# A change to a kernel

A Trainium2 kernel in raw Bass. Each change is traced through the code before it is run; then its result is given, and at the end why.

## The inputs

From the reference program:

~~~python
D_MODEL = 1024
BATCH = 1
SEQ = 1024
DEPTH = 1
ATT_HEADS = 16
ATT_HEAD_DIM = 64
KV_LATENT = 128
IDX_HEADS = 8
IDX_DIM = 64
TOPK_MAX = 256
Q_BLOCK = 128
REL_BUCKETS = 32
REL_MAX_DIST = 128
SSM_INNER = 2 * D_MODEL
SSM_HEAD_DIM = 64
SSM_HEADS = SSM_INNER // SSM_HEAD_DIM
SSM_GROUPS = 4
SSM_HEADS_PER_GROUP = SSM_HEADS // SSM_GROUPS
SSM_STATE = 128
SSM_CONV = 4
SSM_CHUNK = 128
SSM_XBC = SSM_INNER + 2 * SSM_GROUPS * SSM_STATE
FFN_DIM = 2816
FFN_CONV = 3
EPS = 1e-6
IN_SPLITS = (
    ATT_HEADS * ATT_HEAD_DIM,
    KV_LATENT,
    IDX_HEADS * IDX_DIM,
    IDX_DIM,
    IDX_HEADS,
    SSM_INNER,
    SSM_XBC,
    SSM_HEADS,
    D_MODEL,
    D_MODEL,
)
IN_COLS = sum(IN_SPLITS)
MEM_TOKENS = 256
ROPE_THETA = 10000.0
RMS_EPS = 1e-6
NEG_INF = -1e30
MLA_HEADS = 8
Q_LORA = 256
KV_LORA = 128
MLA_NOPE = 64
MLA_ROPE = 32
MLA_QK = MLA_NOPE + MLA_ROPE
MLA_V = 64
MLA_W = MLA_HEADS * MLA_V
DIFF_HEADS = 4
DIFF_D = 32
DIFF_V = 2 * DIFF_D
MEM_HEADS = 4
def setup_inputs(seed=0):
    out = dict(first_inputs(seed))
    for name, value in second_inputs(seed + 1).items():
        if name != "x":
            out[name + "_2"] = value
    return out
def setup_inputs(seed=0):
    import zlib
    import numpy as np
    out = dict(_drawn_inputs(seed))
    spreads = {}
    factors = {'kv_norm': 5.002,
     'conv_ssm_b': 6.474,
     'conv_ffn_b': 7.479,
     'norm_g_2': 8.0,
     'mla_q_norm_g_2': 8.0,
     'mla_kv_norm_g_2': 8.0,
     'mla_qn_g_2': 8.0,
     'mla_kn_g_2': 8.0,
     'diff_qn_g_2': 8.0,
     'diff_kn_g_2': 8.0,
     'diff_lambda_2': 3.97,
     'diff_subln_g_2': 8.0,
     'mem_norm_g_2': 8.0,
     'mem_qn_g_2': 8.0,
     'mem_kn_g_2': 8.0}
    for name, (base, spread) in spreads.items():
        noise = np.random.default_rng([zlib.crc32(name.encode()), seed]).standard_normal(out[name].shape)
        drawn = base * np.exp(spread * noise) if base else spread * noise
        out[name] = __import__('jax').numpy.asarray(drawn.astype(out[name].dtype))
    for name, factor in factors.items():
        out[name] = (out[name] * factor).astype(out[name].dtype)
    return out
~~~

## The kernel

This version passes the check below. Parts that the changes do not touch are left out, as marked.

~~~python
import math
from contextlib import ExitStack
import numpy as np
import concourse.bass as bass
from concourse import mybir
F32 = mybir.dt.float32
BF16 = mybir.dt.bfloat16
I32 = mybir.dt.int32
F32R = mybir.dt.float32r
ALU = mybir.AluOpType
ACT = mybir.ActivationFunctionType
AX = mybir.AxisListType
P = 128
S = 1024
D = 1024
TT = S // P
KT = D // P
# ... lines 18 to 22 left out
INNER = 2048
SSMH = 32
GROUPS = 4
HPG = SSMH // GROUPS
# ... lines 27 to 29 left out
XT = (INNER + 2 * GROUPS * 128) // P
# ... lines 31 to 33 left out
MEMT = 256
MLAH, NOPE, ROPE, MQK = 8, 64, 32, 96
DH, DD = 8, 32
# ... lines 37 to 52 left out
def hybrid_two_blocks(nc, t):
    ctx = ExitStack()
    with ctx:
        def sb(name, shape, dt=F32):
            return ctx.enter_context(nc.sbuf_tensor(name, shape, dt))
        def sem(name):
            return ctx.enter_context(nc.semaphore(name))
        arena_at = -(-nc.sbuf_base // 32) * 32
        arena = sb("arena", [P, 49 * Kf])
# ... lines 62 to 67 left out
        def at(off, *shape):
            o, n = int(off * Kf), int(np.prod(shape))
            v = arena[:, o:o + n]
            if len(shape) == 2:
                v = v.rearrange("p (a b) -> p a b", b=shape[1])
            if len(shape) == 3:
                v = v.rearrange("p (a b c) -> p a b c", b=shape[1], c=shape[2])
            return v
        ident = sb("ident", [P, P])
        tri = sb("tri", [P, P])
        after = sb("after", [P, P])
        ones = sb("ones", [P, P])
        strip = sb("strip", [P, S], BF16)
        decay_out = sb("decay_out", [P, 2, 2 * SSMH])
        future = decay_out[:, :, :].rearrange("p a b -> p (a b)")
        cols = sb("cols", [P, 4, P])
        rows = sb("rows", [P, 544])
        dtbuf = sb("dtbuf", [P, TT, 2, SSMH])
        dt, adt = dtbuf[:, :, 0, :], dtbuf[:, :, 1, :]
        cosb = dtbuf[:, :, 0, 0:16]
        sinb = dtbuf[:, :, 0, 16:32]
        stat = sb("stat", [P, 256])
        neghalf = sb("neghalf", [P, 1])
        negmax = sb("negmax", [P, 4])
        rsum = sb("rsum", [P, 8])
        rinv = sb("rinv", [P, 8])
        lam = sb("lam", [P, 8])
        r_dtb, r_alog, r_dskip = rows[:, 0:32], rows[:, 32:64], rows[:, 64:96]
        r_qn, r_kn = rows[:, 96:192], rows[:, 192:288]
        r_dqn, r_dkn, r_sub = rows[:, 288:320], rows[:, 320:352], rows[:, 352:416]
        r_mqn, r_mkn = rows[:, 416:480], rows[:, 480:544]
        ROWS = [("dt_bias", r_dtb), ("a_log", r_alog), ("d_skip", r_dskip),
                ("mla_qn_g_2", r_qn), ("mla_kn_g_2", r_kn), ("diff_qn_g_2", r_dqn),
# ... lines 101 to 123 left out
        tile_of, before = {}, {}
        def bank(name, n=1):
            b = turn[0] if turn[0] + n <= 8 else 0
            turn[0] = (b + n) % 8
            before[name] = owner[b:b + n]
            used[b] += 1
            owner[b:b + n] = [(b, used[b])] * n
            tile_of[name] = (b, used[b], n)
            return psum_of(name)
        def psum_of(name):
            b, _, n = tile_of[name]
            return psum[:, b, :] if n == 1 else psum[:, b:b + n, :].rearrange("p a b -> p (a b)")
        def full(name):
            return filled[tile_of[name][0]]
        def completed(name):
            return filled[tile_of[name][0]], tile_of[name][1]
        def empty(name):
            return evacuated[tile_of[name][0]]
        def written(name):
            return evacuated[tile_of[name][0]], tile_of[name][1] + 1
        def vacated(name, k=0):
            b, count = before[name][k]
            return evacuated[b], count + 1
# ... lines 147 to 182 left out
        def w_cols(name, w, k0, kn, lo, n, gate=0, split=False):
            weight(name, [(kn, n, 0, n, w[:, k0:k0 + kn, lo:lo + n])], gate, split)
        def w_wide(name, w, kn, lo, n, gate=0, split=False):
# ... lines 186 to 205 left out
        for half in range(2):
# ... lines 207 to 221 left out
        for c, (lo, n) in enumerate(IN2):
# ... lines 223 to 230 left out
        squared = sem("squared")
# ... lines 232 to 245 left out
        dt_steps = sem("dt_steps")
        z_in = [sem(f"z_in{i}") for i in range(2)]
        step_made = sem("step_made")
        decayed = sem("decayed")
# ... lines 250 to 255 stand in the diff
        x_again = sem("x_again")
        gate_out = [sem(f"gate_out{i}") for i in range(2)]
        gate_in = sem("gate_in")
        merged_ready = sem("merged_ready")
# ... lines 260 to 268 left out
        pos_in = sem("pos_in")
        dn_spent = sem("dn_spent")
        angle = sem("angle")
        trig = sem("trig")
# ... lines 273 to 278 stand in the diff
        lam_steps = sem("lam_steps")
        hT = at(0, KT, S)
        x_tok = at(8, TT, D)
        hs = at(16, 2, D)
# ... lines 283 to 316 left out
        yb = [at(4 + 2 * n, INNER) for n in range(2)]
        state = at(8, INNER)
        zc = [at(10 + 2 * n, INNER) for n in range(2)]
# ... lines 320 to 324 left out
        yoff = at(45, 512)
# ... lines 326 to 332 left out
        x1, x1E = at(0, TT, D), at(16, TT, D)
        hsE, junkE = at(24, 2, D), at(40, D)
        h2T = at(8, KT, S)
        h2hi, h2lo = [[rounded(off + k) for k in range(KT)] for off in (0, 8)]
        accF = [at(38 + n, S) for n in range(2)]
        actT = at(16, FT, S)
        act_parts = [[[rounded(off + n) for n in range(2)] for off in offs]
                     for offs in ((12, 14), (8, 38))]
        memx, memT, memkv, kmT = at(8, 2, D), at(10, KT, MEMT), at(40, 2, 512), at(11.25, 2, MEMT)
        nfb = at(12, D)
        h3T = at(16, KT, S)
        h3hi, h3lo = [[rounded(off + k) for k in range(KT)] for off in (0, 16)]
        hs3, junkG = at(38, 2, D), at(24, D)
        pA, pB, pZ = at(8, TT, 416), at(24, TT, 1024), at(32, TT, 1024)
        trigT = [at(13 + 0.125 * n, TT, 16) for n in range(5)]
        invf, posf, pos_i = at(13.75, 16), at(13.8125, TT), at(13.875, TT).bitcast(I32)
        lamv = at(14, 4, 32)
        dsq = at(14.5, 768)
        vM = at(12, TT, 512)
# ... lines 352 to 358 stand in the diff
        y2hi, y2lo = [[rounded(off + k) for k in range(KT)] for off in (8, 0)]
        def rings_of(g):
            return A1 if g < N1 else A2
        stat_col, stat_n, stat_at = {}, {}, {}
        squared_n = {}
# ... lines 364 to 369 left out
        for c in range(TT):
            chain(("ssd", c), 16 + 4 * c, 4)
# ... lines 372 to 392 left out
        squared_n = {name: n + 1 for n, name in enumerate(sq_order)}
# ... lines 394 to 403 left out
        def stat_of(name, k=None):
            col, width = stat_at[name]
            return stat[:, col:col + width] if k is None else stat[:, col + k:col + k + 1]
        def rooted(name):
            return rstd_ready, stat_n[name]
        def bc(ap, n, axis=2):
            shape = list(ap.shape)
            return ap.unsqueeze(axis).broadcast_to(shape[:axis] + [n] + shape[axis:])
        block = ctx.enter_context(nc.Block())
        def chunks(n):
            return [(lo, min(n, lo + 512)) for lo in range(0, n, 512)]
# ... lines 415 to 417 left out
        for i in range(TT):
            for h in range(HEADS):
                r, j = 64 * (h % 2), h // 2
                units1.append(unit(
                    "a", i, i + 1, qT[r:r + 64, j, i * P:(i + 1) * P],
                    lambda lo, hi, r=r, j=j: kT[r:r + 64, j, lo:hi],
# ... lines 424 to 426 left out
        for i in range(TT):
            for h in range(MLAH):
                units2.append(unit(
                    "m", i, i + 1, qTm[0:MQK, h, i * P:(i + 1) * P],
                    lambda lo, hi, h=h: kTm[0:MQK, h, lo:hi],
                    lambda b, h=h: vM[:, b, h * 64:h * 64 + 64], h=h, mask=strip[:, (7 - i) * P:S]))
        for i in range(TT):
            for m in range(2 * DH // 2):
                r, j = 32 * (m % 4), m // 4
                units2.append(unit(
                    "d", i, i + 1, pB[r:r + 32, i, j * P:(j + 1) * P],
                    lambda lo, hi, r=r, j=j: pB[r:r + 32, lo // P:hi // P, 256 + j * P:256 + (j + 1) * P],
                    lambda b, m=m: pB[:, b, 512 + 64 * (m // 2):576 + 64 * (m // 2)], h=m,
                    mask=strip[:, (7 - i) * P:S]))
        for i in range(TT):
            for h in range(MEMH):
                r, j = 64 * (h % 2), h // 2
                units2.append(unit(
                    "e", i, 2, pB[r:r + 64, i, 768 + j * P:768 + (j + 1) * P],
                    lambda lo, hi, r=r, j=j: kmT[r:r + 64, j, lo:hi],
# ... lines 447 to 454 left out
        def _(pe):
            def mm(out, lhsT, rhs, start=True, stop=True):
                return pe.matmul(out, lhsT, rhs, start=start, stop=stop)
            def tr(out, src):
                n = src.shape[0]
                return pe.transpose(out, src, ident[0:n, 0:n])
# ... lines 461 to 516 left out
            def token_rows_parts(name, n, kn, xhigh, xlow, key=None):
# ... lines 518 to 520 left out
                for k in range(kn):
# ... lines 522 to 526 left out
                    for tt in range(TT):
                        here = slice(tt * P, (tt + 1) * P)
# ... lines 529 to 664 left out
            def ssd_front(c):
                here = slice(c * P, (c + 1) * P)
# ... lines 667 to 678 left out
            def ssd_tail(n):
                c, g = n // GROUPS, n % GROUPS
                here = slice(c * P, (c + 1) * P)
# ... lines 682 to 684 left out
                for h in range(HPG):
                    lo = (HPG * g + h) * 64
# ... lines 687 to 698 left out
            NG = TT * GROUPS
            for n in range(NG + 4):
# ... lines 701 to 713 left out
                if n >= 4 and (n - 4) % GROUPS == 3:
                    cc = (n - 4) // GROUPS
# ... lines 716 to 740 left out
            def memory():
                norm_tiles("mx", hs3, 2 * TT, range(2))
                for tt in range(2):
                    for half in range(2):
                        pe.wait_ge(*written(("mx", tt, half)))
# ... lines 746 to 748 left out
                for tt in range(2):
                    out = bank(("mem", tt))
                    pe.wait_ge(*vacated(("mem", tt)))
                    for k in range(KT):
                        last = mm(out, memT[:, k, tt * P:(tt + 1) * P], ws[k // 2][:, k % 2, :], k == 0, k == KT - 1)
                    last.then_inc(full(("mem", tt)), 1)
# ... lines 755 to 758 left out
            for c in range(2):
                outs = [bank(("dn", c, tt)) for tt in range(TT)]
                for tt in range(TT):
                    pe.wait_ge(*vacated(("dn", c, tt)))
                for k in range(FT):
# ... lines 764 to 768 left out
                    for tt in range(TT):
                        here = slice(tt * P, (tt + 1) * P)
                        last = three(outs[tt], ah[:, here], al[:, here], wh[:, k % 2, :], wl[:, k % 2, :],
                                     k == 0, k == FT - 1)
                        if k == FT - 1:
                            last.then_inc(full(("dn", c, tt)), 1)
# ... lines 775 to 783 left out
            for tt in range(TT):
                for half in range(2):
                    pe.wait_ge(*written(("h3", tt, half)))
            for c, (lo, n) in enumerate(IN2):
# ... lines 788 to 794 left out
            for k in range(3):
                for half in range(2):
                    four(("cqT", k, half), [pA[:, 4 * half + n, k * P:(k + 1) * P] for n in range(4)])
            pe.wait_ge(w_small_in, 32)
# ... lines 799 to 828 stand in the diff
            end_phase(pe)
            pe.wait_ge(phase_done, 4 * 10)
            for tt in range(TT):
                for half in range(2):
                    four(("yT2", tt, half), [pZ[:, tt, (4 * half + n) * P:(4 * half + n + 1) * P] for n in range(4)])
            for tt in range(TT):
                for half in range(2):
                    pe.wait_ge(*written(("yT2", tt, half)))
# ... lines 837 to 839 left out
        def _(sp):
# ... lines 841 to 852 left out
            for name, dst in ROWS:
                src = t[name]
                n = src.shape[-1]
                sp.dma_start(dst, bass.AP(src.tensor, src.offset, [[0, P], [1, n]])).then_inc(rows_in, 16)
            def relative_bias():
                sp.wait_ge(*written("bias"))
# ... lines 859 to 863 left out
            def gate_rows():
                sp.wait_ge(phase_done, 4 * 3)
                for c in range(TT):
                    if c >= 2:
                        sp.wait_ge(gated, c - 1)
                    sp.dma_start(zc[c % 2], z_d[c * P:(c + 1) * P, :]).then_inc(z_in[c % 2], 16)
# ... lines 870 to 878 left out
            def mla_weights():
                sp.wait_ge(phase_done, 4 * 8)
                sp.dma_start(wuq, kp(t["w_uq_2"][0])).then_inc(w_small_in, 16)
                sp.dma_start(wukv, t["w_ukv_2"][0]).then_inc(w_small_in, 16)
            ahead = {"w_uk": relative_bias, ("x", 0): tokens_again, ("so", 0, 0): gate_rows,
                     ("so", 1, 4): branch_inputs, (("o", 1), 0): residual, (("o2", 0), 0): mla_weights}
            for n, (name, slot, earlier, pieces, gate) in enumerate(order):
# ... lines 886 to 891 left out
                for dst, src in pieces:
                    sp.dma_start(dst, src).then_inc(wslot_in[slot], 16)
                if n == len(order) - 1:
                    sp.dma_start(xo.rearrange("p a n -> p (a n)"), x3_d).then_inc(back_in[3], 16)
            for tt in range(TT):
                sp.wait_ge(*written(("o2", 1, tt)))
# ... lines 898 to 900 left out
        def _(pool):
# ... lines 902 to 925 left out
            pool.affine_select(out=after[:, :], in_=after[:, :], compare_op=ALU.is_gt, fill=0.0, base=0,
# ... lines 927 to 929 left out
            pool.affine_select(out=future, in_=future, compare_op=ALU.is_ge, fill=LOW, base=0,
# ... lines 931 to 939 left out
            end_phase(pool)
            pool.wait_ge(phase_done, 4 * 2)
            split_weights(*[("x", j) for j in range(XT)])
# ... lines 943 to 949 stand in the diff
                        pool.wait_ge(*completed(("sg", (n - 2) // GROUPS, (n - 2) % GROUPS)))
# ... lines 951 to 956 stand in the diff
            pool.wait_ge(phase_done, 4 * 4)
            split_weights(*[("so", half, j) for half in range(2) for j in range(KT)])
            split_weights(*[("ao", j) for j in range(KT)])
# ... lines 960 to 1002 left out
        def _(act):
            def copy(out, name, src=None, func=ACT.Copy, scale=1.0):
                act.wait_ge(*completed(name))
                src = psum_of(name) if src is None else src
                act.activation(out, src, func, scale=scale).then_inc(empty(name), 1)
            def high_part(out, src):
                return act.activation(out, src, ACT.Copy).then_inc(high_made, 1)
            def square_sum(name, src, junk, k=None):
                act.drain()
                ins = act.activation(junk, src, ACT.Square, accum_out=stat_of(name, k))
# ... lines 1013 to 1091 left out
            def attend(units, base):
                n = len(units)
                for s in range(n + 3):
                    if s < n:
                        u, g = units[s], base + s
                        scores_ring, probs_ring, _ = rings_of(g)
                        act.wait_ge(*written(("S", g)))
# ... lines 1099 to 1104 left out
                    if 0 <= s - 3 and units[s - 3]["ph"] == "a" and units[s - 3]["h"] == HEADS - 1:
# ... lines 1106 to 1109 left out
                        act.wait_ge(*written(("aT", i, 1)))
# ... lines 1111 to 1127 left out
            for j in range(XT):
                act.wait_ge(*written(("xc", j)))
# ... lines 1130 to 1132 left out
            NG = TT * GROUPS
            for n in range(NG + 4):
                c, g = n // GROUPS, n % GROUPS
                if n < NG:
                    if g == 0:
                        copy(btok[c % 2], ("bt", c))
                        if c >= 3:
                            act.wait_ge(*written(("yo", c - 2, GROUPS - 1)))
                        if c >= 2:
                            act.wait_ge(*written(("st", c - 2, GROUPS - 1)))
                        copy(decay_out[:, c % 2, :], ("ea", c), psum_of(("ea", c))[:, 0:2 * SSMH], ACT.Exp)
                    if n >= 2:
                        act.wait_ge(*completed(("yd", (n - 2) // GROUPS, (n - 2) % GROUPS)))
                    copy(mix[n % 2], ("sg", c, g), func=ACT.Exp)
                if n >= 5 and (n - 5) % GROUPS == 0:
                    cc = (n - 5) // GROUPS
                    act.wait_ge(gated, cc + 1)
# ... lines 1150 to 1155 stand in the diff
                        act.wait_ge(*completed(("yt", cc, q)))
                        src = psum_of(("yt", cc, q))
                        for m in range(4):
                            ins = act.activation(yT[:, 4 * q + m, cc * P:(cc + 1) * P], src[:, m * P:(m + 1) * P], ACT.Copy,
                                                 scale=cols[:, 1, 4 * q + m:4 * q + m + 1])
                        ins.then_inc(empty(("yt", cc, q)), 1)
# ... lines 1162 to 1168 left out
            for j in range(KT):
                copy(mergedT[:, j, :], ("so", 0, j))
# ... lines 1171 to 1182 left out
            for n in range(TT + 1):
                if n < TT:
                    act.wait_ge(*written(("o", 1, n)))
                    square_sum(("h2", n), x1E[:, n, :], junkE).then_inc(squared, 1)
                    act.dma_start(x1_d[:, n * D:(n + 1) * D], x1E[:, n, :]).then_inc(x1_out, 16)
# ... lines 1188 to 1194 left out
            for j in range(FT):
                act.wait_ge(*written(("ug", j)))
# ... lines 1197 to 1200 left out
            act.dma_start(memx, t["mem_2"][0].rearrange("(a p) n -> p a n", p=P)).then_inc(mem_in, 16)
            act.dma_start(x1.rearrange("p a n -> p (a n)"), x1_d).then_inc(back_in[2], 16)
            for k in range(FT):
# ... lines 1204 to 1206 left out
                if k == 3:
                    act.wait_ge(mem_in, 16)
                    for tt in range(2):
                        square_sum(("mem", tt), memx[:, tt, :], hs3[:, tt, :]).then_inc(squared, 1)
# ... lines 1211 to 1216 left out
            act.dma_start(nfb, bass.AP(nf.tensor, nf.offset, [[0, P], [1, D]])).then_inc(nf_in, 16)
# ... lines 1218 to 1231 left out
            for n in range(TT + 3):
                if n < TT:
                    act.wait_ge(*written(("dn", 1, n)))
                    square_sum(("x3", n), x1[:, n, :], junkG).then_inc(squared, 1)
                if 2 <= n < TT + 2:
                    act.wait_ge(resid, n - 1)
                    act.dma_start(x3_d[:, (n - 2) * D:(n - 1) * D], x1[:, n - 2, :]).then_inc(x3_out, 16)
                    square_sum(("h3", n - 2), x1[:, n - 2, :], junkG).then_inc(squared, 1)
# ... lines 1240 to 1245 left out
            act.wait_ge(*written(("h3", TT - 1, 1)))
            for k in range(KT):
                high_part(h3hi[k], h3T[:, k, :])
            for c in range(len(IN2)):
                for tt in range(TT):
# ... lines 1251 to 1253 left out
                    elif c < 3:
                        copy(pB[:, tt, 512 * (c - 1):512 * c], name)
                    else:
                        copy(pZ[:, tt, 512 * (c - 3):512 * (c - 2)], name, func=ACT.Silu)
                if c == 0:
                    act.wait_ge(angle, 1)
                    act.activation(trigT[3], trigT[1], ACT.Sin)
                    act.activation(trigT[4], trigT[1], ACT.Sin, scale=0.5)
                    act.activation(lam[:, 2:4], lam[:, 0:2], ACT.Exp).then_inc(trig, 1)
            for x in (0, 1, 2, 3, 6, 7):
                for half in range(2):
                    name = ("dT", x, half)
                    scale = -DD ** -0.5 if x < 2 else 1.0 if x < 4 else -64 ** -0.5
                    copy(pB[:, 4 * half:4 * half + 4, x * P:(x + 1) * P], name,
                         psum_of(name).rearrange("p (a b) -> p a b", b=P), scale=scale)
            end_phase(act)
            act.wait_ge(phase_done, 4 * 8)
            for k in range(3):
# ... lines 1272 to 1293 stand in the diff
            attend(units2, N1)
            end_phase(act)
            act.wait_ge(phase_done, 4 * 10)
            for tt in range(TT):
                for half in range(2):
                    name = ("yT2", tt, half)
                    copy(yT2[:, 4 * half:4 * half + 4, tt * P:(tt + 1) * P], name,
                         psum_of(name).rearrange("p (a b) -> p a b", b=P))
# ... lines 1302 to 1305 left out
        def _(dve):
            def tt_(out, a, b, op):
                return dve.tensor_tensor(out=out, in0=a, in1=b, op=op)
            def stt(out, a, scalar, b, op0, op1):
                return dve.scalar_tensor_tensor(out=out, in0=a, scalar=scalar, in1=b, op0=op0, op1=op1)
            def mean(name, n):
                v = stat_of(name)
                dve.tensor_scalar(v, v, 1.0 / n, EPS, ALU.mult, ALU.add).then_inc(mean_ready, 1)
            def heads(ap, n):
                return ap.rearrange("p (h c) -> p h c", h=n)
            def with_gain(key, dst, m, col, tiles):
                for tt in tiles:
                    for half in range(2):
                        dve.wait_ge(*completed((key, tt, half)))
                        src = psum_of((key, tt, half)).rearrange("p (a b) -> p a b", b=P)
                        g = cols[:, m, col + 4 * half:col + 4 * half + 4]
                        tt_(dst[:, 4 * half:4 * half + 4, tt * P:(tt + 1) * P], src, bc(g, P), ALU.mult).then_inc(empty((key, tt, half)), 1)
# ... lines 1323 to 1329 left out
            for m, r in enumerate(COL_ROWS):
                ins = dve.tensor_copy(cols[:, m, 0:r], src[:, m * P:m * P + r])
            ins.then_inc(empty("cols"), 1)
            dve.wait_ge(*completed("bias"))
            dve.tensor_copy(bias_row[0:HEADS, :], psum_of("bias")[0:HEADS, 0:384]).then_inc(empty("bias"), 1)
            dve.drain()
            for n in range(TT):
                dve.wait_ge(squared, squared_n[("x", n)])
                mean(("x", n), D)
            with_gain("hx", hT, 0, 120, range(TT))
            dve.wait_ge(*written(("c", TT - 1)))
# ... lines 1341 to 1413 left out
            def attend(units, base):
                n = len(units)
                for s in range(n + 3):
                    if s < n:
# ... lines 1418 to 1421 left out
                        if u["ph"] == "a":
                            lo = max(0, w - 256)
# ... lines 1424 to 1430 left out
                    if s >= 3:
# ... lines 1432 to 1439 left out
                        if u["ph"] == "a":
                            if h == 0 and i:
                                dve.wait_ge(*completed(("aT", i - 1, 1)))
                            ins = dve.tensor_scalar(att[:, 0, h * 64:h * 64 + 64], o, r, None, ALU.mult)
                        elif u["ph"] == "m":
                            z = pZ[:, i, h * 64:h * 64 + 64]
                            ins = stt(z, o, r, z, ALU.mult, ALU.mult)
                        elif u["ph"] == "e":
                            z = pZ[:, i, 768 + h * 64:832 + h * 64]
                            ins = stt(z, o, r, z, ALU.mult, ALU.mult)
                        else:
                            d = od[:, i, (h // 2) * 64:(h // 2) * 64 + 64]
                            if h % 2 == 0:
                                ins = dve.tensor_scalar(d, o, r, None, ALU.mult)
                            else:
                                tt_(r, r, lam[:, 4:5], ALU.mult)
                                dve.drain()
                                ins = stt(d, o, r, d, ALU.mult, ALU.add)
                        ins.then_inc(empty(("O", g)), 1)
# ... lines 1459 to 1463 left out
            for j in range(XT):
# ... lines 1465 to 1468 left out
                for m in (2, 1, 0):
                    dve.drain()
                    ins = stt(a[:, 3 - m:S], u[:, 0:S - 3 + m], cols[:, 0, m * XT + j:m * XT + j + 1], a[:, 3 - m:S],
                              ALU.mult, ALU.add)
                ins.then_inc(empty(("xc", j)), 1)
            end_phase(dve)
            dve.wait_ge(phase_done, 4 * 3)
            NG = TT * GROUPS
            tri4 = bc(tri[:, :], GROUPS, 1)
            def ssd_front(c):
                for g in range(GROUPS):
# ... lines 1480 to 1486 left out
                    tt_(heads(xdt[c % 2][:, span], HPG), src, bc(dt[:, c, hs_], 64), ALU.mult).then_inc(empty(("xt", c, g)), 1)
                dve.wait_ge(*completed(("cb", c)))
                tt_(heads(cbm[c % 2], GROUPS), heads(psum_of(("cb", c)), GROUPS), tri4, ALU.mult).then_inc(empty(("cb", c)), 1)
                dve.drain()
            def ssd_mix(n):
                c, g = n // GROUPS, n % GROUPS
                dve.wait_ge(*written(("sg", c, g)))
                m = heads(mix[n % 2], HPG)
                tail = m[:, :, P - 1:P].broadcast_to([P, HPG, 64])
                if c < TT - 1:
                    if n >= 2:
                        dve.wait_ge(*completed(("st", (n - 2) // GROUPS, (n - 2) % GROUPS)))
                    tt_(heads(xds[n % 2], HPG), heads(xdt[c % 2][:, g * 512:(g + 1) * 512], HPG), tail, ALU.mult)
                    dve.drain()
                tt_(m, m, bc(cbm[c % 2][:, g * P:(g + 1) * P], HPG, 1), ALU.mult).then_inc(mixed, 1)
            def ssd_tail(n):
                c, g = n // GROUPS, n % GROUPS
                span = slice(g * 512, (g + 1) * 512)
                hs_ = slice(HPG * g, HPG * (g + 1))
                y = yb[c % 2][:, span]
                dve.wait_ge(*completed(("yd", c, g)))
                tt_(y, y, psum_of(("yd", c, g)), ALU.add).then_inc(empty(("yd", c, g)), 1)
                dve.wait_ge(*written(("ea", c)))
                h = state[:, span]
                if c:
# ... lines 1512 to 1524 stand in the diff
            for n in range(NG + 3):
                c, g = n // GROUPS, n % GROUPS
                if n < NG:
                    if g == 0:
                        ssd_front(c)
# ... lines 1530 to 1546 stand in the diff
                low_part(("y", k), ylo[k], yT[:, k, :], yhi[k])
            for j in range(KT):
                m = mergedT[:, j, :]
                dve.wait_ge(*written(("so", 0, j)))
                dve.wait_ge(*completed(("so", 1, j)))
                tt_(m, m, psum_of(("so", 1, j)), ALU.add).then_inc(empty(("so", 1, j)), 1)
# ... lines 1553 to 1558 left out
            for j in range(KT + 1):
                if j < KT:
# ... lines 1561 to 1563 left out
                    tt_(gate, gate, psum_of(("ao", j)), ALU.mult).then_inc(empty(("ao", j)), 1)
                    dve.drain()
                    tt_(m, m, gate, ALU.add).then_inc(merged_ready, 1)
# ... lines 1567 to 1570 left out
            def add_to(x, key, c, tt):
                part = x[:, tt, c * 512:(c + 1) * 512]
                dve.wait_ge(*completed((key, c, tt)))
                tt_(part, part, psum_of((key, c, tt)), ALU.add).then_inc(empty((key, c, tt)), 1)
# ... lines 1575 to 1577 left out
            for n in range(TT + 5):
                if n < TT:
                    add_to(x1E, "o", 1, n)
                if 1 <= n <= TT:
                    dve.wait_ge(squared, squared_n[("h2", n - 1)])
# ... lines 1583 to 1592 left out
            for j in range(FT):
                pair = [(actT[:, j, :], ("ug", j), j), (accF[j % 2], ("uv", j), FT + j)]
                for a, name, ch in pair:
# ... lines 1596 to 1601 left out
                    for m in (1, 0):
                        if m == 0:
                            dve.drain()
                        ins = stt(a[:, 2 - m:S], u[:, 0:S - 2 + m], cols[:, 2, 44 * m + ch:44 * m + ch + 1], a[:, 2 - m:S],
# ... lines 1606 to 1611 left out
            for k in range(FT):
                hi, lo = act_parts[0][k % 2]
# ... lines 1614 to 1635 left out
            for tt in range(2):
                ins = tt_(km[:, tt], km[:, tt], bc(r_mkn, 4, 1), ALU.mult)
            ins.then_inc(sq_ready, 1)
            for k in range(FT):
                hi, lo = act_parts[1][k % 2]
# ... lines 1641 to 1674 left out
            for n in range(2):
                dve.tensor_tensor_reduce(out=dsq[:, 32 * n:32 * n + 32], in0=lamv[:, 2 * n, :], in1=lamv[:, 2 * n + 1, :],
                                         scale=1.0, scalar=0.0, op0=ALU.mult, op1=ALU.add, accum_out=lam[:, n:n + 1])
# ... lines 1678 to 1696 left out
            cc = stat_of("cc")
# ... lines 1698 to 1701 left out
            dve.wait_ge(*rooted("cc"))
            tt_(pA[:, :, 0:256], pA[:, :, 0:256], bc(cc[:, 0:TT], 256), ALU.mult)
            tt_(pA[:, :, 256:384], pA[:, :, 256:384], bc(cc[:, TT:2 * TT], 128), ALU.mult).then_inc(heads_ready, 1)
# ... lines 1705 to 1713 left out
            for tt in range(TT):
                dve.wait_ge(*written(("in2", 1, tt)))
# ... lines 1716 to 1722 left out
            dve.wait_ge(*rooted("dd"))
# ... lines 1724 to 1732 left out
            for tt in range(TT):
                dve.wait_ge(*written(("in2", 2, tt)))
# ... lines 1735 to 1737 left out
                dve.reduce_sum(stat[:, 16 + 4 * tt:20 + 4 * tt], heads(dsq[:, 0:256], 4), axis=AX.X)
                dve.drain()
            dve.drain()
            mean("mqm", 64)
            dve.wait_ge(*rooted("mqm"))
            for tt in range(TT):
                q = heads(pB[:, tt, 768:1024], 4)
                tt_(q, q, bc(stat_of("mqm")[:, 4 * tt:4 * tt + 4], 64), ALU.mult)
            dve.drain()
            for tt in range(TT):
                q = heads(pB[:, tt, 768:1024], 4)
                ins = tt_(q, q, bc(r_mqn, 4, 1), ALU.mult)
            ins.then_inc(heads_ready, 1)
# ... lines 1751 to 1767 stand in the diff
                    dve.drain()
# ... lines 1769 to 1774 stand in the diff
            dve.drain()
            tt_(odsq, od, od, ALU.mult)
            dve.drain()
            dve.reduce_sum(stat_of("sub"), odsq.rearrange("p a (h c) -> p (a h) c", c=64), axis=AX.X)
            dve.drain()
            mean("sub", 64)
            o3 = od.rearrange("p a (h c) -> p (a h) c", c=64)
            dve.wait_ge(*rooted("sub"))
            tt_(o3, o3, bc(stat_of("sub"), 64), ALU.mult)
            dve.drain()
            tt_(o3, o3, bc(r_sub, 32, 1), ALU.mult)
# ... lines 1786 to 1813 left out
~~~

## The check

Each version is built for the chip and then run in the instruction-level simulator with its race detector on. The run must end, and the outputs must be finite and agree with the reference within bounds. A version can fail by a data race, a semaphore race, a deadlock, NaN or inf, wrong values, a read of memory that it has not written, or a refusal by the build. The simulator fills memory that was never written with NaN and refuses most reads of bytes that still belong to an earlier tile. The race detector takes semaphore waits and drains, with what follows from them, as order. Queue order serves between TensorE's matmuls and transposes, except in the row-tile case below; on another engine it does not order a compute instruction's write after an earlier compute instruction's read, whatever the distance. It also counts as data races, when nothing orders them, two engines on one PSUM bank and 32-partition quadrant, reads included; two matmuls from different row tiles of one tiling mode into one bank and quadrant; and two Pool instructions in which different Q7 cores both read or both write the same 16 partitions, the cores being counted from each operand's start partition. A wait on an engine's compute instruction covers its earlier compute instructions. Most reads of SBUF or PSUM bytes last written under another tensor's name are refused, padding included.

## Change 1, to the kernel above

~~~diff
--- before.py
+++ after.py
@@ -250,6 +250,8 @@
         mixed = sem("mixed")
         xds_ready = sem("xds_ready")
         state_ready = sem("state_ready")
+        y_summed = sem("y_summed")
+        state_decayed = sem("state_decayed")
         gated = sem("gated")
         ynorm = sem("ynorm")
         back_in = [sem(f"back_in{i}") for i in range(6)]
@@ -273,6 +275,7 @@
         w_small_in = sem("w_small_in")
         heads_ready = sem("heads_ready")
         sq_ready = sem("sq_ready")
+        sq_made = sem("sq_made")
         gate2 = sem("gate2")
         y_ready = sem("y_ready")
         out_done = sem("out_done")
@@ -352,7 +355,8 @@
         qTm, kTm = at(0, MLAH, S), at(16, MLAH, S)
         cqT, ckv2T = at(41, 2, S), at(43, S)
         wuq, wukv = at(44, 2, 768), at(45.5, D)
-        qtok, ktok, htmp = at(46.5, 768), at(47.25, 768), at(48, 768)
+        qtok, ktok = [at(46.5, 768), at(48, 768)], [at(47.25, 768), at(11.25, 768)]
+        htmp = at(48.75, 256)
         A2 = rings(41, (43, 44, 45), 46)
         od, odsq = at(8, TT, 256), at(12, TT, 256)
         yT2, xo = at(0, KT, S), at(16, TT, D)
@@ -799,30 +803,33 @@
             for k in range(3):
                 for half in range(2):
                     pe.wait_ge(*written(("cqT", k, half)))
-            for tt in range(TT):
-                here = slice(tt * P, (tt + 1) * P)
-                out = bank(("uq", tt), 2)
-                pe.wait_ge(*vacated(("uq", tt)))
-                pe.wait_ge(*vacated(("uq", tt), 1))
-                for lo, hi in chunks(768):
-                    for k in range(2):
-                        last = mm(out[:, lo:hi], cqT[:, k, here], wuq[:, k, lo:hi], k == 0, k == 1)
-                last.then_inc(full(("uq", tt)), 1)
-                out = bank(("ukv", tt), 2)
-                pe.wait_ge(*vacated(("ukv", tt)))
-                pe.wait_ge(*vacated(("ukv", tt), 1))
-                for lo, hi in chunks(D):
-                    last = mm(out[:, lo:hi], ckv2T[:, here], wukv[:, lo:hi])
-                last.then_inc(full(("ukv", tt)), 1)
-                for key, src, n in (("qTm", qtok, 2 * tt), ("kTm", ktok, 2 * tt + 1)):
+            for tt in range(TT + 1):
+                if tt < TT:
+                    here = slice(tt * P, (tt + 1) * P)
+                    out = bank(("uq", tt), 2)
+                    pe.wait_ge(*vacated(("uq", tt)))
+                    pe.wait_ge(*vacated(("uq", tt), 1))
+                    for lo, hi in chunks(768):
+                        for k in range(2):
+                            last = mm(out[:, lo:hi], cqT[:, k, here], wuq[:, k, lo:hi], k == 0, k == 1)
+                    last.then_inc(full(("uq", tt)), 1)
+                    out = bank(("ukv", tt), 2)
+                    pe.wait_ge(*vacated(("ukv", tt)))
+                    pe.wait_ge(*vacated(("ukv", tt), 1))
+                    for lo, hi in chunks(D):
+                        last = mm(out[:, lo:hi], ckv2T[:, here], wukv[:, lo:hi])
+                    last.then_inc(full(("ukv", tt)), 1)
+                if tt == 0:
+                    continue
+                for key, src, n in (("qTm", qtok, 2 * tt - 2), ("kTm", ktok, 2 * tt - 1)):
                     pe.wait_ge(heads_ready, 4 + n)
                     for half in range(2):
-                        out = bank((key, tt, half))
-                        pe.wait_ge(*vacated((key, tt, half)))
+                        out = bank((key, tt - 1, half))
+                        pe.wait_ge(*vacated((key, tt - 1, half)))
                         for m in range(4):
                             h = 4 * half + m
-                            last = tr(out[0:MQK, m * P:(m + 1) * P], src[:, h * MQK:(h + 1) * MQK])
-                        last.then_inc(full((key, tt, half)), 1)
+                            last = tr(out[0:MQK, m * P:(m + 1) * P], src[(tt - 1) % 2][:, h * MQK:(h + 1) * MQK])
+                        last.then_inc(full((key, tt - 1, half)), 1)
             end_phase(pe)
             pe.wait_ge(phase_done, 4 * 9)
             attend(units2, N1, None)
@@ -943,7 +950,7 @@
             end_phase(pool)
             pool.wait_ge(phase_done, 4 * 3)
             NG = TT * GROUPS
-            for n in range(NG + 4):
+            for n in range(NG + 5):
                 c, g = n // GROUPS, n % GROUPS
                 if n < NG:
                     if n >= 2:
@@ -951,6 +958,22 @@
                     pool.tensor_tensor(out=step[n % 2].rearrange("p (h l) -> p h l", l=P),
                                        in0=bc(tri[:, :], HPG, 1), in1=bc(adt[:, c, HPG * g:HPG * (g + 1)], P),
                                        op=ALU.mult).then_inc(step_made, 1)
+                m = n - 2
+                if GROUPS <= m < NG - GROUPS:
+                    c, g = m // GROUPS, m % GROUPS
+                    h = state[:, g * 512:(g + 1) * 512].rearrange("p (h c) -> p h c", h=HPG)
+                    pool.wait_ge(*completed(("yo", c, g)))
+                    pool.wait_ge(*written(("ea", c)))
+                    pool.tensor_tensor(out=h, in0=h, in1=bc(decay_out[:, c % 2, SSMH + HPG * g:SSMH + HPG * (g + 1)], 64),
+                                       op=ALU.mult).then_inc(state_decayed, 1)
+                if n >= 5 and (n - 5) % GROUPS == 0:
+                    cc = (n - 5) // GROUPS
+                    if cc:
+                        pool.wait_ge(y_summed, GROUPS * cc)
+                    else:
+                        pool.wait_ge(*written(("yd", 0, GROUPS - 1)))
+                    pool.wait_ge(z_in[cc % 2], 16 * (cc // 2 + 1))
+                    pool.tensor_tensor(out=yb[cc % 2], in0=yb[cc % 2], in1=zc[cc % 2], op=ALU.mult).then_inc(gated, 1)
                 if n >= 6 and (n - 6) % GROUPS == 0:
                     power(("ssd", (n - 6) // GROUPS))
             end_phase(pool)
@@ -1150,6 +1173,13 @@
                     for gg in range(GROUPS):
                         ins = square_sum(("ssd", cc), yb[cc % 2][:, gg * 512:(gg + 1) * 512], junk, gg)
                     ins.then_inc(squared, 1)
+                if n >= 6 and (n - 6) % GROUPS == 0:
+                    cc = (n - 6) // GROUPS
+                    act.wait_ge(*rooted(("ssd", cc)))
+                    for gg in range(GROUPS):
+                        y = yb[cc % 2][:, gg * 512:(gg + 1) * 512]
+                        ins = act.activation(y, y, ACT.Copy, scale=stat_of(("ssd", cc), gg))
+                    ins.then_inc(ynorm, 1)
                 if n >= 7 and (n - 7) % GROUPS == 0:
                     cc = (n - 7) // GROUPS
                     for q in range(4):
@@ -1272,22 +1302,31 @@
                 for half in range(2):
                     dst = cqT[:, k, :] if k < 2 else ckv2T
                     copy(dst[:, half * 512:half * 512 + 512], ("cqT", k, half), scale=cols[:, 1, 40 + k:41 + k])
-            for tt in range(TT):
-                if tt:
-                    act.wait_ge(*completed(("qTm", tt - 1, 1)))
-                copy(qtok, ("uq", tt), psum_of(("uq", tt))[:, 0:768])
-                if tt:
-                    act.wait_ge(*completed(("kTm", tt - 1, 1)))
-                act.wait_ge(*completed(("ukv", tt)))
-                src = psum_of(("ukv", tt)).rearrange("p (h c) -> p h c", c=128)
-                kh = ktok.rearrange("p (h c) -> p h c", c=MQK)
-                act.activation(vM[:, tt, :].rearrange("p (h c) -> p h c", c=64), src[:, :, 64:128], ACT.Copy)
-                act.activation(kh[:, :, 64:96], bc(pA[:, tt, 384:416], MLAH, 1), ACT.Copy)
-                copy(kh[:, :, 0:64], ("ukv", tt), src[:, :, 0:64])
+            for tt in range(TT + 1):
+                if tt < TT:
+                    if tt >= 2:
+                        act.wait_ge(*completed(("qTm", tt - 2, 1)))
+                    act.wait_ge(*completed(("uq", tt)))
+                    src = psum_of(("uq", tt))[:, 0:768]
+                    act.activation(qtok[tt % 2], src, ACT.Copy)
+                    act.drain()
+                    act.activation(src, src, ACT.Square).then_inc(sq_made, 1)
+                    if tt >= 2:
+                        act.wait_ge(*completed(("kTm", tt - 2, 1)))
+                    act.wait_ge(*completed(("ukv", tt)))
+                    src = psum_of(("ukv", tt)).rearrange("p (h c) -> p h c", c=128)
+                    kh = ktok[tt % 2].rearrange("p (h c) -> p h c", c=MQK)
+                    act.activation(vM[:, tt, :].rearrange("p (h c) -> p h c", c=64), src[:, :, 64:128], ACT.Copy)
+                    act.activation(kh[:, :, 64:96], bc(pA[:, tt, 384:416], MLAH, 1), ACT.Copy)
+                    act.activation(kh[:, :, 0:64], src[:, :, 0:64], ACT.Copy)
+                    act.drain()
+                    act.activation(src[:, :, 0:96], kh, ACT.Square).then_inc(sq_made, 1)
+                if tt == 0:
+                    continue
                 for key, dst, scale in (("qTm", qTm, -MQK ** -0.5), ("kTm", kTm, 1.0)):
                     for half in range(2):
-                        name = (key, tt, half)
-                        copy(dst[0:MQK, 4 * half:4 * half + 4, tt * P:(tt + 1) * P], name,
+                        name = (key, tt - 1, half)
+                        copy(dst[0:MQK, 4 * half:4 * half + 4, (tt - 1) * P:tt * P], name,
                              psum_of(name)[0:MQK, :].rearrange("p (a b) -> p a b", b=P), scale=scale)
             end_phase(act)
             act.wait_ge(phase_done, 4 * 9)
@@ -1512,13 +1551,12 @@
                     dve.wait_ge(*completed(("yo", c, g)))
                     tt_(heads(yoff, HPG), heads(psum_of(("yo", c, g)), HPG), bc(decay_out[:, c % 2, hs_], 64),
                              ALU.mult).then_inc(empty(("yo", c, g)), 1)
-                    if c < TT - 1:
-                        tt_(heads(h, HPG), heads(h, HPG), bc(decay_out[:, c % 2, SSMH + HPG * g:SSMH + HPG * (g + 1)], 64),
-                            ALU.mult)
                     dve.drain()
-                    tt_(y, y, yoff, ALU.add)
+                    tt_(y, y, yoff, ALU.add).then_inc(y_summed, 1)
                 if c < TT - 1:
                     dve.wait_ge(*completed(("st", c, g)))
+                    if c:
+                        dve.wait_ge(state_decayed, n - GROUPS + 1)
                     src = psum_of(("st", c, g))
                     (tt_(h, h, src, ALU.add) if c else dve.tensor_copy(h, src)).then_inc(empty(("st", c, g)), 1)
                 dve.drain()
@@ -1530,17 +1568,10 @@
                     ssd_mix(n)
                 if 1 <= n <= NG:
                     ssd_tail(n - 1)
-                if n >= 4 and (n - 4) % GROUPS == 0:
-                    cc = (n - 4) // GROUPS
-                    dve.wait_ge(z_in[cc % 2], 16 * (cc // 2 + 1))
-                    tt_(yb[cc % 2], yb[cc % 2], zc[cc % 2], ALU.mult).then_inc(gated, 1)
                 if n >= 6 and (n - 6) % GROUPS == 0:
                     cc = (n - 6) // GROUPS
                     dve.wait_ge(squared, squared_n[("ssd", cc)])
                     mean(("ssd", cc), INNER // GROUPS)
-                    y = heads(yb[cc % 2], GROUPS)
-                    dve.wait_ge(*rooted(("ssd", cc)))
-                    tt_(y, y, bc(stat_of(("ssd", cc)), 512), ALU.mult).then_inc(ynorm, 1)
             end_phase(dve)
             dve.wait_ge(phase_done, 4 * 4)
             for k in range(2 * KT):
@@ -1751,17 +1782,17 @@
             dve.drain()
             end_phase(dve)
             dve.wait_ge(phase_done, 4 * 8)
-            for tt in range(TT):
-                sides = (("mq", qtok, r_qn, ("uq", tt)), ("mk", ktok, r_kn, ("ukv", tt)))
-                for key, x, gain, name in sides:
-                    dve.wait_ge(*written(name))
-                    dve.drain()
-                    tt_(htmp, x, x, ALU.mult)
-                    dve.drain()
-                    dve.reduce_sum(stat_of((key, tt)), heads(htmp, MLAH), axis=AX.X)
+            def head_squares(tt):
+                for n, (key, name, w) in enumerate((("mq", ("uq", tt), MQK), ("mk", ("ukv", tt), 128))):
+                    squares = psum_of(name)[:, 0:MLAH * w].rearrange("p (h c) -> p h c", c=w)[:, :, 0:MQK]
+                    dve.wait_ge(sq_made, 2 * tt + n + 1)
+                    dve.reduce_sum(stat_of((key, tt)), squares, axis=AX.X).then_inc(empty(name), 1)
                     dve.drain()
                     mean((key, tt), MQK)
-                for key, x, gain, name in sides:
+            head_squares(0)
+            for tt in range(TT):
+                sides = (("mq", qtok[tt % 2], r_qn), ("mk", ktok[tt % 2], r_kn))
+                for key, x, gain in sides:
                     xh = heads(x, MLAH)
                     dve.wait_ge(*rooted((key, tt)))
                     tt_(xh, xh, bc(stat_of((key, tt)), MQK), ALU.mult)
@@ -1769,6 +1800,9 @@
                     tt_(xh, xh, bc(gain, MLAH, 1), ALU.mult)
                     dve.drain()
                     rotate(xh[:, :, 64:96].rearrange("p h (a c) -> p h a c", a=2), tt, MLAH, htmp).then_inc(heads_ready, 1)
+                    dve.drain()
+                if tt < TT - 1:
+                    head_squares(tt + 1)
             end_phase(dve)
             dve.wait_ge(phase_done, 4 * 9)
             attend(units2, N1)
~~~

### Trace

1. The diff, hunk by hunk.
- New semaphores `y_summed`, `state_decayed`, `sq_made`.
- `qtok`, `ktok` become pairs at 46.5/48 and 47.25/11.25; `htmp` moves to 48.75, 256 wide.
- PE: the `qTm`/`kTm` transposes lag one tile behind `uq`/`ukv`; the `bank()` order changes.
- Pool: loop to `NG + 5`; takes over the state decay (`m = n - 2`) and the gating of `yb` by `zc`.
- ACT: takes over the `ynorm` scaling; squares q and k into the `uq`/`ukv` PSUM banks and raises `sq_made`.
- DVE: drops the decay, the gating and the `rooted(("ssd", cc))` scaling; raises `y_summed`, waits `state_decayed`; `head_squares` reads PSUM and raises `empty`.

2. Layout. Units are 1024 floats. `qtok[1]` is 48 to 48.75, `htmp` 48.75 to 49, the arena's end (`49 * Kf`). `ktok[1]` is 11.25 to 12. `pA = at(8, TT, 416)` ends at 8 + 3.25 = 11.25 and `vM` starts at 12, so the gap fits exactly.
But `kmT = at(11.25, 2, MEMT)` occupies 11.25 to 11.75. Is it live? The "e" units read `kmT[r:r + 64, j, lo:hi]` in `attend(units2, ...)`, after `phase_done, 4 * 9`. ACT writes `ktok[1]` after `phase_done, 4 * 8`, at tt = 1, 3, 5, 7, over all 128 partitions. The writer of `kmT` is left out. The printed phase-8 code of PE (`cqT`, `uq`, `ukv`, transposes), ACT and DVE holds no write to `kmT` after these. `memory()` and the `km` scaling by `r_mkn` stand in the earlier FFN phase. So `kmT` is overwritten with the normalised, rotated MLA keys of tile 7 before use. Both views are the tensor `arena`, and phase barriers order the accesses: finite wrong values in memory attention.

3. State decay on Pool. m runs 4 to 27 (c = 1 to 6), 24 increments. DVE tail n waits `state_decayed, n - GROUPS + 1`: n = 4 gives 1, n = 27 gives 24. The counts match. Pool writes h after `completed(("yo", c, g))`, PE's read of the state. The prior DVE write of h raises `empty(("st", c - 1, g))`; PE's wait before `yo` is left out. PE needs the updated state for `yo`, and Pool inherits that order. Operands are in SBUF on the same partitions, legal for Pool.

4. `decay_out` slot reuse. ACT rewrites slot c % 2 after `written(("st", c - 2, GROUPS - 1))`. That DVE add followed `state_decayed` for (c-2, 3), which covers Pool's four reads. For c = 2 there is no Pool read of chunk 0. Closed by that wait.

5. Gating. For cc = 0, `written(("yd", 0, 3))` is DVE's last write of `yb[0]`. For cc = 1, `y_summed >= 4`: tails 4 to 7 each raise one, so 4 marks the end of chunk 1. For cc = 7 at n = 33, 28 is reached. Order closed. SP's `gated, c - 1` still protects `zc`.

6. Deadlock in the SSD loop? Pool at n waits `yo` for m = n-2; at n = 5 it waits DVE tail 3 (DVE trip 4). DVE tail 4 (trip 5) needs Pool trip 6, which comes after the gate at trip 5. At n = 9 Pool waits for tail 7's `y_summed`, which needs tail 6 and so decay m = 6, issued in trip 8. `power` at n = 6 needs DVE's `mean` at trip 6, after tail 5, which needs decay m = 5 at Pool trip 7. Pool trip 6 ends with `power(("ssd", 0))`.

7. Following that. DVE trip 6 runs `ssd_mix(6)`, then `ssd_tail(5)`: c = 1, g = 1, `dve.wait_ge(state_decayed, 5 - 4 + 1)` = 2. Pool raises 1 at trip 6 (m = 4) and 2 at trip 7 (m = 5). Between them stands `power(("ssd", 0))` at the end of trip 6. The body of `power` is left out. Its data path is printed: DVE's `mean` writes `stat_of(name)` and raises `mean_ready`, and consumers wait `rstd_ready` through `rooted`. Pool's `power` turns the mean into the inverse root, so it must follow `mean(("ssd", 0), ...)`. That `mean` stands in DVE trip 6 (`n >= 6 and (n - 6) % GROUPS == 0`), after `ssd_tail(n - 1)`. So:
- DVE in tail 5 waits `state_decayed >= 2`;
- Pool's second decay is in trip 7, behind `power` in trip 6;
- `power` waits for DVE's `mean`, behind tail 5.
A cycle. Checking the loop order: the printed lines give `if 1 <= n <= NG: ssd_tail(n - 1)` before the `n >= 6` block, and Pool's `power` block is last in its trip, after the decay with `m = n - 2` = 4. DVE's tail lags by 1, Pool's decay by 2. Nothing else raises `state_decayed`. The hang holds on every schedule, given that `power` waits for the mean.

8. Is the cycle reached, or a race met first? Pool trips 0 to 5 proceed; trip 6 decays m = 4 after `yo` (1, 0), releasing tail 4 in DVE trip 5. ACT squares chunk 0 at n = 5 after `gated`. DVE's next write of `yb[0]` (`ssd_front(2)`, trip 8, lines left out) is ordered after PE's transposes only by an unseen wait; it lies past the hang. Pool's gate and decays touch each partition from its own core; the cross-core warning of the Trainium skill's GPSIMD Engine Reference does not bite. In `ssd_tail`, the drain before `tt_(y, y, yoff, ...)` remains. No printed race precedes trip 6.

9. ACT's scaling at n = 6 writes y after its squares at n = 5. The wait on `rooted` follows `squared`, `mean` and `power`, which orders it. ACT also stops here, on `rooted(("ssd", 0))`.

10. MLA phase, briefly. `heads_ready`: tt = 1 gives n = 0, 1, waits 4 and 5, as before. `sq_made` counts 2tt+1 and 2tt+2 match. ACT's square writes fp32 to PSUM after a drain; DVE reads the bank only after `sq_made`, then frees it. `qtok[tt % 2]` reuse waits on the transposes of tt-2. Banks: `uq`, `ukv` take four, transposes four, so `uq` tt+1 waits `head_squares(tt)`, which needs only ACT's trip tt. The width `rotate` needs in `htmp` is left out.

11. Weighing. The cycle of step 7 falls in phase 3 and does not depend on timing; it rests on `power` waiting for `mean_ready`, which the data flow requires. The `kmT` overwrite of step 2 is in phase 8, never reached, and would give wrong values. The forecast is a deadlock at DVE's `state_decayed >= 2`.

Verdict before the run: it deadlocks (chance of passing: 2 in 100).

### Result

The version deadlocked.

~~~text
DeadlockException: Deadlock detected!
simulate(): machine quiescent with 12 timeline(s) still parked — deadlock:
  Core 0: PL waits for DVE, DVE waits for PL.
  The program has branches, so an instruction said to be still to come may never run.
  Core 0: PL is stuck at I-18001 (TensorTensor, kernel.py:913): mean_ready (Sem137) is 9 and must be >= 10. DVE I-24551 (TensorScalarPtr, kernel.py:1352) would add 1, but comes 2 instructions after I-24548, where DVE is stuck; 54 more instructions would add to it.
  Core 0: DVE is stuck at I-24548 (TensorTensor, kernel.py:1347): state_decayed (Sem163) is 1 and must be >= 2. PL I-18006 (TensorTensor, kernel.py:967) would add 1, but comes 3 instructions after I-18001, where PL is stuck; 22 more instructions would add to it.
  Core 0: ACT is stuck at I-20379 (Activation, kernel.py:1181): rstd_ready (
~~~

## Trying a fix

Step 7 found it: `PL` waits for `mean_ready` 10 in `power(("ssd", 0))`; `DVE` waits for `state_decayed` 2. The message is cut at `ACT`. The repair places `power` after decay `m = 5`. Step 2's `kmT` overlap is mended too, by moving `ktok[1]`.

~~~diff
--- before.py
+++ after.py
@@ -356,5 +356,5 @@
         cqT, ckv2T = at(41, 2, S), at(43, S)
         wuq, wukv = at(44, 2, 768), at(45.5, D)
-        qtok, ktok = [at(46.5, 768), at(48, 768)], [at(47.25, 768), at(11.25, 768)]
+        qtok, ktok = [at(46.5, 768), at(48, 768)], [at(47.25, 768), at(8, 768)]
         htmp = at(48.75, 256)
         A2 = rings(41, (43, 44, 45), 46)
@@ -975,6 +975,6 @@
                     pool.wait_ge(z_in[cc % 2], 16 * (cc // 2 + 1))
                     pool.tensor_tensor(out=yb[cc % 2], in0=yb[cc % 2], in1=zc[cc % 2], op=ALU.mult).then_inc(gated, 1)
-                if n >= 6 and (n - 6) % GROUPS == 0:
-                    power(("ssd", (n - 6) // GROUPS))
+                if n >= 7 and (n - 7) % GROUPS == 0:
+                    power(("ssd", (n - 7) // GROUPS))
             end_phase(pool)
             pool.wait_ge(phase_done, 4 * 4)
~~~

Pool trip 7 now raises `state_decayed` to 2 before `power`, so tail 5 and `mean` can finish; the last power is at trip 35 of 0 to 36. `ktok[1]` covers floats 0 to 767 of `pA`: the `cqT` transposes are done, tile 0's rope was read before a drain, and tile 1's starts at 800. Left-out PE waits in phase 3 and the width `rotate` needs remain risks, but a pass is likelier. Chance of passing: 72 in 100.

The patched version passed the check.

The run confirms that the loop ends, with right values, once `power` stands one trip later, so that `power(("ssd", 0))` is behind the decay of `m = 5`; it was not run on a chip. The patch cures the cycle and keeps the whole change. `power` now also stands behind Pool's next `step` and decay, and ACT's scaling still waits for `power`. Moving `ktok[1]` was not tested alone, so the harm of the `kmT` overlap is not proven.

## Why change 1 failed

An increment queued behind a blocked instruction cannot arrive until that instruction is released. Here Pool and DVE each waited for an increment queued behind the other's wait, as the code's per-engine order and the message show. Before the change `mean` stood in the same place, but DVE decayed the state itself, so `ssd_tail` had no `state_decayed` wait.

A chip would hang too: the Trainium skill's Debugging Trainium Hangs lists unsatisfiable semaphore waits as a cause.

The trace in hindsight. Step 7 decided it. It rested on the left-out body of `power`; the message confirms the `mean_ready` wait, and the run with `power` moved bears the cycle out.

Step 10 is false twice. "`uq` tt+1 waits `head_squares(tt)`" fails for tt = 0: `("uq", 1)` shares no bank with tile 0's pair. "needs only ACT's trip tt" omits that, for tt above 0, `head_squares(tt)` is queued behind DVE's `rooted((key, tt - 1))` waits.

Steps 2, 3 and 8 rested on left-out lines: the `kmT` writer, PE's wait before `yo`, `ssd_front`. The patched version removes step 2's overlap; its wrong values were not run.

To carry over. When work moves to another engine and a new cross-engine wait appears, above all inside a skewed loop, write out the queues of the engines involved trip by trip. Check that no wait standing ahead of the needed increment depends, directly or through other engines, on an instruction queued behind the new wait.
